# A change to a kernel

A Trainium2 kernel in Tile. Each change is traced through the code before it is run; then its result is given, and at the end why.

## The inputs

From the reference program:

~~~python
D_MODEL = 1024
BATCH = 1
SEQ = 512
DEPTH = 1
GM_W = 512
GM_GROUPS = 4
GM_CHUNK = 128
ML_H = 4
ML_DH = 128
ML_W = ML_H * ML_DH
ML_CHUNK = 64
CONV_K = 4
NSA_H = 8
NSA_G = 2
NSA_R = NSA_H // NSA_G
NSA_DH = 64
NSA_W = NSA_H * NSA_DH
NSA_KV = NSA_G * NSA_DH
NSA_NB = 3
CMP_BLOCK = 32
CMP_STRIDE = 16
SEL_BLOCK = 64
TOP_N = 8
WINDOW = 512
NSA_QC = 32
N_BRANCH = 3
D_FF = 4 * D_MODEL
EPS = 1e-6
NEG = -1e30
BIG = 1e4
F32 = jnp.float32
SPLIT_SIZES = (GM_W, GM_W, ML_W, ML_W, ML_W, ML_W, ML_H, ML_H, NSA_W, NSA_KV, NSA_KV, NSA_KV, NSA_KV, NSA_KV, NSA_KV, NSA_H * NSA_NB, D_MODEL, D_MODEL, D_MODEL)
P_TOTAL = sum(SPLIT_SIZES)
kernel_name = 'hybrid_gmlp_mlstm_nsa_block'
_first_inputs = setup_inputs
_narrow_inputs = setup_inputs
~~~

The reference program's inputs, by name, type and shape:

~~~text
x: float32 [1, 512, 1024]
c: float32 [1, 1024]
g_norm1: float32 [1, 1024]
g_norm2: float32 [1, 1024]
w_ada: float32 [1, 1024, 6144]
b_ada: float32 [1, 6144]
w_in: float32 [1, 1024, 7456]
gm_ln_g: float32 [1, 512]
gm_ln_b: float32 [1, 512]
gm_ws: float32 [1, 4, 128, 128]
gm_bs: float32 [1, 4, 128]
ml_conv_w: float32 [1, 4, 1024]
ml_conv_b: float32 [1, 1024]
ml_gate_b: float32 [1, 8]
ml_norm_g: float32 [1, 512]
nsa_pe_k: float32 [1, 32, 64]
nsa_pe_v: float32 [1, 32, 64]
nsa_phi_k1: float32 [1, 2048, 64]
nsa_phi_k2: float32 [1, 64, 64]
nsa_phi_v1: float32 [1, 2048, 64]
nsa_phi_v2: float32 [1, 64, 64]
w_up_a: float32 [1, 512, 1024]
w_up_b: float32 [1, 512, 1024]
w_up_c: float32 [1, 512, 1024]
w_out: float32 [1, 1024, 1024]
w_mlp1: float32 [1, 1024, 4096]
w_mlp2: float32 [1, 4096, 1024]
g_final: float32 [1024]
~~~

## The kernel

This version passes the check below. Parts that the changes do not touch are left out, as marked.

~~~python
from contextlib import ExitStack
import concourse.bass as bass
import concourse.tile as tile
from concourse import mybir
from concourse.masks import make_identity
from concourse._compat import with_exitstack
F32 = mybir.dt.float32
F32R = mybir.dt.float32r
AF = mybir.ActivationFunctionType
ALU = mybir.AluOpType
AX = mybir.AxisListType
P = 128
S = 512
D = 1024
KD = D // P
NT = S // P
FF = 4096
NF = FF // P
EPS = 1e-6
NEG = -1e33
GELU_C = 0.7978845608028654
GELU_A = 0.044715
ML_SCALE = 128.0 ** -0.5
FILL_AT = (2,3,4,4)
DVE_HI = True
SB_BUFS = 3
PRE_FILL = 16
SPLIT_SB = (0,1)
SLOPES = [2.0 ** (-(h + 1)) for h in range(8)]
V_C, V_G1, V_G2, V_SH1, V_SC1, V_SH2, V_SC2, V_CB, V_CW, V_PEK, V_PEV, V_LNG, V_LNB, V_NG, V_N = (
    0, 8, 16, 24, 32, 40, 48, 56, 64, 96, 128, 160, 164, 168, 172)
R_GB, R_BS = 0, 8
ZT_NKC, ZT_NVC, ZT_GU, ZT_MQK, ZT_SIG = 0, 1, 2, 6, 14
def boff(tb):
    return tb * (tb + 1) // 2 * P
def doff(sb):
    return [0, 512, 896, 1152][sb]
@with_exitstack
def trunk_kernel(ctx: ExitStack, tc: tile.TileContext, x, vecs, rows, late_rows, ada1, w_ada,
                 w_early, w_zt, w_tok, w_small, phi1, phi2, ws_t, w_up, w_out, w_m1, w_m2, out):
    nc = tc.nc
    V, A, G, T = nc.vector, nc.scalar, nc.gpsimd, nc.tensor
    const = ctx.enter_context(tc.tile_pool(name="const", bufs=1))
    stream = ctx.enter_context(tc.tile_pool(name="stream", bufs=2))
    small = ctx.enter_context(tc.tile_pool(name="small", bufs=2))
    psum = ctx.enter_context(tc.tile_pool(name="psum", bufs=2, space=bass.MemoryType.PSUM))
    work = ctx.enter_context(tc.tile_pool(name="work", bufs=1))
    nsa_scope, first_scope, win_scope, gm_scope, ml_scope = [ExitStack() for _ in range(5)]
    nsa = nsa_scope.enter_context(tc.tile_pool(name="nsa", bufs=1, reuse_waits="tile"))
    first = first_scope.enter_context(tc.tile_pool(name="first", bufs=1, reuse_waits="tile"))
    SLOTS = {"h": 16, "yc": 8, "kv": 20, "mr": 8}
    def page(tag, name, dt=F32, width=S):
        t = work.tile([P, 520 if tag == "kv" else S], dt, name=name, tag=tag, bufs=SLOTS[tag])
        return t[:, :width]
    def temp(pool, name, tag, bufs, dt=F32, width=S):
        return pool.tile([P, width], dt, name=name, tag=tag, bufs=bufs)
    def bank(tag, name):
        return psum.tile([P, 512], F32, name=name, tag=tag)
    def f(ap):
        return ap.bitcast(F32)
    def split(hi, lo, src, scale=None):
        if scale is None:
            A.copy(hi, src)
            V.tensor_tensor(lo, src, f(hi), op=ALU.subtract)
        else:
            A.activation(hi, src, AF.Copy, scale=scale)
            V.scalar_tensor_tensor(lo, src, scale, f(hi), op0=ALU.mult, op1=ALU.subtract)
    def load(src, cols):
        raw = stream.tile([P, D], F32, name="w_raw", tag="raw", bufs=3)
        nc.sync.dma_start(raw[:, :cols], src)
        return raw[:, :cols]
    def chunk(src, cols=D, pool_lo=False, dve_hi=False):
        raw = load(src, cols)
        hi = stream.tile([P, D], F32R, name="w_hi", tag="hi")[:, :cols]
        lo = stream.tile([P, D], F32R, name="w_lo", tag="lo")[:, :cols]
        V.tensor_copy(hi, raw) if dve_hi else A.copy(hi, raw)
        (G if pool_lo else V).tensor_tensor(lo, raw, f(hi), op=ALU.subtract)
        return hi, lo
    def mm3(ps, ah, al, bh, bl, first, last):
        T.matmul(ps, ah, bh, start=first, stop=False)
        T.matmul(ps, ah, bl, start=False, stop=False)
        T.matmul(ps, al, bh, start=False, stop=last)
    def rstd_of(ss, n, name, scale=1.0 / D):
        r = small.tile([P, n], F32, name=name)
        V.tensor_scalar(r, ss, scale, EPS, op0=ALU.mult, op1=ALU.add)
        G.tensor_tensor(r, r, mhalf[:, 0:r.shape[1]], op=ALU.pow)
        return r
    def tsl(tb):
        return slice(tb * P, (tb + 1) * P)
    vec = const.tile([P, V_N], F32, name="vec")
    nc.sync.dma_start(vec, vecs)
    xt = []
    for tb in range(NT):
        pr = []
        for hf in range(2):
            t = page("kv", "x_in")
            nc.sync.dma_start(t, x[tsl(tb), hf * 512:(hf + 1) * 512])
            pr.append(t)
        xt.append(pr)
    ident = const.tile([P, P], F32, name="ident")
    make_identity(nc, ident)
    mhalf = const.tile([P, 16], F32, name="mhalf")
    G.memset(mhalf, -0.5)
    ones = const.tile([P, P], F32, name="ones")
    V.memset(ones, 1.0)
    cond = const.tile([P, KD], F32, name="cond")
    cth = small.tile([P, KD], F32, name="cth")
    A.activation(cth, vec[:, V_C:V_C + 8], AF.Tanh, scale=0.5)
    V.scalar_tensor_tensor(cth, cth, 1.0, vec[:, V_C:V_C + 8], op0=ALU.add, op1=ALU.mult)
    V.tensor_scalar(cond, cth, 0.5, None, op0=ALU.mult)
    bsc1 = nsa.tile([P, 8], F32, name="bsc1")
    V.tensor_scalar(bsc1, vec[:, V_SC1:V_SC1 + 8], 1.0, None, op0=ALU.add)
    ss1 = small.tile([P, NT, 2], F32, name="ss1")
    xT = [first.tile([P, 4, S], F32, name=f"xT{hf}") for hf in range(2)]
    for tb in range(NT):
        for hf in range(2):
# ... lines 117 to 123 left out
            if hf == 0:
                A.activation(junk, xi, AF.Square, accum_out=ss1[:, tb, 0:1])
                V.tensor_copy(dst, src)
            else:
                V.scalar_tensor_tensor(junk, xi, 1.0, xi, op0=ALU.mult, op1=ALU.mult, accum_out=ss1[:, tb, 1:2])
                A.copy(dst, src)
    ssum = small.tile([P, NT], F32, name="ssum")
    V.tensor_tensor(ssum, ss1[:, :, 0], ss1[:, :, 1], op=ALU.add)
    r1 = rstd_of(ssum, NT, "r1")
    rb = first.tile([P, S], F32, name="rb")
    dg = first.tile([P, S], F32, name="dg")
    for tb in range(NT):
# ... lines 136 to 139 left out
    def early_mod(j):
        raws = []
        for q in range(4):
            raw = temp(first, "ada_raw", "ada", 8)
            nc.sync.dma_start(raw, ada1[j][:, q * 512:(q + 1) * 512])
            raws += [raw[:, 0:256], raw[:, 256:512]]
        ws_early[j] = chunk(w_early[j], 768, pool_lo=True)
        if j == 0:
            accs_[j] = [(w, cond[:, k:k + 1]) for k, w in enumerate(raws)]
            return
        acc = temp(first, "ada_acc", "acc", 2, width=D)
        prod = [acc[:, i * 256:(i + 1) * 256] for i in (1, 2, 3)]
        acc = acc[:, 0:256]
        for k, w in enumerate(raws):
            if k in (3, 5, 7):
                A.activation(prod[(k - 3) // 2], w, AF.Copy, scale=cond[:, k:k + 1])
            elif k == 0:
                V.tensor_scalar(acc, w, cond[:, 0:1], None, op0=ALU.mult)
            else:
                V.scalar_tensor_tensor(acc, w, cond[:, k:k + 1], acc, op0=ALU.mult, op1=ALU.add)
        G.tensor_tensor(prod[0], prod[0], prod[1], op=ALU.add)
        G.tensor_tensor(prod[0], prod[0], prod[2], op=ALU.add)
        V.tensor_tensor(acc, acc, prod[0], op=ALU.add)
        accs_[j] = [(acc, ones[:, 0:1])]
    def early_h(j):
        tp = bank("T", "ada_T")
        ts_ = accs_.pop(j)
        for i, (a, c_) in enumerate(ts_):
            for u in range(2):
                T.matmul(tp[:, u:u + 1], a[:, u * P:(u + 1) * P], c_, start=i == 0 and u == 0,
                         stop=i == len(ts_) - 1 and u == 1)
        if j == 0:
            rp = bank("T", "r_T")
            T.matmul(rp, ones, dg, start=True, stop=True)
            A.copy(rb, rp)
        ab = small.tile([P, 2], F32, name="ab")
# ... lines 176 to 180 left out
        A.activation(hi, h, AF.Identity, bias=ab[:, 1:2])
# ... lines 182 to 184 left out
    with tc.manual_schedule(engines={mybir.EngineType.PE}):
        early_mod(0)
        early_h(0)
        for j in range(KD):
            wh, wl = ws_early.pop(j)
            if j + 1 < KD:
                early_mod(j + 1)
            for i in range(6):
                T.matmul(early[i], wh[:, tsl(i)], hh[j], start=j == 0, stop=False)
            if j + 1 < KD:
                early_h(j + 1)
            for i in range(6):
                T.matmul(early[i], wh[:, tsl(i)], hl[j], start=False, stop=False)
                T.matmul(early[i], wl[:, tsl(i)], hh[j], start=False, stop=j == KD - 1)
    master = nsa.tile([P, 512], F32, name="master")
    G.iota(master, pattern=[[1, 512]], base=-384, channel_multiplier=-1, allow_small_or_imprecise_dtypes=True)
    G.affine_select(out=master, in_=master, pattern=[[-1, 512]], compare_op=ALU.is_ge, fill=NEG, base=384,
                    channel_multiplier=1)
    cmaster = nsa.tile([P, NT, 32], F32, name="cmaster")
    G.iota(cmaster, pattern=[[-128, NT], [16, 32]], base=0, channel_multiplier=-1,
           allow_small_or_imprecise_dtypes=True)
    G.tensor_scalar(cmaster, cmaster, 15.5, None, op0=ALU.add)
    G.affine_select(out=cmaster, in_=cmaster, pattern=[[128, NT], [-16, 32]], compare_op=ALU.is_ge, fill=NEG,
                    base=-31, channel_multiplier=1)
    flag = const.tile([P, 1], F32, name="flag")
    G.memset(flag, 1.0)
    G.affine_select(out=flag, in_=flag, pattern=[[0, 1]], compare_op=ALU.is_ge, fill=0.0, base=-31,
                    channel_multiplier=1)
    dmask = const.tile([P, P], F32, name="dmask")
    G.memset(dmask, 0.0)
    G.affine_select(out=dmask, in_=dmask, pattern=[[1, P]], compare_op=ALU.is_ge, fill=-NEG, base=0,
                    channel_multiplier=-1)
    p2 = nsa.tile([64, 192], F32, name="p2")
    nc.sync.dma_start(p2, phi2)
    gb = nsa.tile([P, 8], F32, name="gb")
    nc.sync.dma_start(gb, rows[R_GB:R_GB + 8].partition_broadcast(P))
    def zt(n, pool_lo=False, tag="mm"):
        wh, wl = chunk(w_zt[n], D, pool_lo)
        ps = bank(tag, "zt")
        for k in range(KD):
            mm3(ps, wh[:, tsl(k)], wl[:, tsl(k)], hh[k], hl[k], k == 0, k == KD - 1)
        return ps
    def ztok(n, evac, pool_lo=True):
        ps = [bank("mm", "ztok") for _ in range(2)]
        for c in range(2):
            wh, wl = chunk(w_tok[n * 2 + c], D, pool_lo)
            for tb in range(NT):
                o = ps[tb // 2][:, (tb % 2) * 256:(tb % 2) * 256 + 256]
                for kk in range(4):
                    k = 4 * c + kk
                    ws_ = slice(kk * 256, (kk + 1) * 256)
                    T.matmul(o, hh[k][:, tsl(tb)], wh[:, ws_], start=k == 0 and tb % 2 == 0, stop=False)
                    T.matmul(o, hl[k][:, tsl(tb)], wh[:, ws_], start=False, stop=False)
                    T.matmul(o, hh[k][:, tsl(tb)], wl[:, ws_], start=False, stop=k == KD - 1 and tb % 2 == 1)
            if c == 0:
                yield 1
        for tb in range(NT):
# ... lines 242 to 251 left out
    def evac_q(h):
        ps = early[h // 2]
        r = (h % 2) * 64
        o = 64 - r
        A.activation(Q2[h][r:r + 64, :], ps[r:r + 64, :], AF.Copy, scale=0.125)
        V.scalar_tensor_tensor(Q2[h][o:o + 64, :], ps[r:r + 64, :], 0.125, f(Q2[h][r:r + 64, :]), op0=ALU.mult,
                               op1=ALU.subtract)
    def evac_k(br, g):
        ps = early[4 + br]
        r = g * 64
        o = 64 - r
        A.copy(Khh[br, g][r:r + 64, :], ps[r:r + 64, :])
        A.copy(Khh[br, g][o:o + 64, :], ps[r:r + 64, :])
        V.tensor_tensor(Kll[br, g][r:r + 64, :], ps[r:r + 64, :], f(Khh[br, g][r:r + 64, :]), op=ALU.subtract)
        V.tensor_copy(Kll[br, g][o:o + 64, :], f(Kll[br, g][r:r + 64, :]))
# ... lines 267 to 272 left out
    kch = nsa.tile([P, 64], F32R, name="kch")
    kcl = nsa.tile([P, 64], F32R, name="kcl")
    wins = {}
    first_scope.close()
    cw = win_scope.enter_context(tc.tile_pool(name="cw", bufs=1, reuse_waits="tile"))
    def windows(n, ps, pe):
        w = temp(cw, "win", "win", 2, width=D).rearrange("p (m g c) -> p m g c", m=16, g=2)
        G.memset(w[:, :, :, 31:32], 0.0)
        for g in range(2):
            r = g * 64
            for p_ in range(2):
                for half in range(2):
                    src = ps[r:r + 64, :].rearrange("d (c m p) -> d p m c", m=8, p=2)[
                        :, p_, :, half:half + 31]
                    pev = vec[r:r + 64, pe:pe + 32].rearrange("d (m p) -> d p m", p=2)[
                        :, p_, half * 8:half * 8 + 8].unsqueeze(2).to_broadcast([64, 8, 31])
                    V.tensor_tensor(w[p_ * 64:p_ * 64 + 64, half * 8:half * 8 + 8, g, 0:31], src, pev, op=ALU.add)
        wins[n] = halves("win_r", w.rearrange("p m g c -> p m (g c)"), V)
    def halves(name, src, eng):
        t = temp(cw, name, name, 2, F32R, width=2 * D).rearrange("p (m s c) -> p m s c", m=16, s=2)
        A.copy(t[:, :, 0, :], src)
        eng.tensor_tensor(t[:, :, 1, :], src, f(t[:, :, 0, :]), op=ALU.subtract)
        return t
    phis = []
    def compress(n):
# ... lines 298 to 301 left out
        hs = small.tile([64, 64], F32, name="c_hid")
        t1 = small.tile([64, 64], F32, name="c_t1")
# ... lines 304 to 306 left out
        V.tensor_tensor(t1, hs, hs, op=ALU.mult)
        V.tensor_scalar(t1, t1, GELU_A, 1.0, op0=ALU.mult, op1=ALU.add)
        V.tensor_tensor(t1, t1, hs, op=ALU.mult)
        A.activation(t1, t1, AF.Tanh, scale=GELU_C)
        V.scalar_tensor_tensor(t1, t1, 1.0, hs, op0=ALU.add, op1=ALU.mult)
        V.tensor_scalar(hs, t1, 0.5, None, op0=ALU.mult)
        if n == 0:
            kp = bank("S", "kcmp")
            T.matmul(kp[:, :64], p2[:, 0:128], hs, start=True, stop=True)
            split(kch, kcl, kp[:, :64])
            return
        for g in range(2):
            hr = small.tile([64, 4, 32], F32, name="c_rep")
# ... lines 320 to 322 left out
            vv = nsa.tile([P, 128], F32R, name=f"vc{g}")
# ... lines 324 to 330 left out
    V32 = [nsa.tile([P, 2, 2, 128], F32, name=f"v32_{tb}") for tb in range(NT)]
    mg = const.tile([P, NT, 8], F32, name="mg")
    gate = const.tile([P, NT, 24], F32, name="gate")
    gv3 = gate.rearrange("p t (h b) -> p t h b", b=3)
    sm = [bank(t, "sm") for t in ("mm", "mm", "acc", "acc")]
    for c, (k0, k1) in enumerate(((0, 3), (3, 6), (6, 8))):
        wh, wl = chunk(w_small[:, k0 * 288:k1 * 288], (k1 - k0) * 288, pool_lo=True)
        for tb in range(NT):
            for k in range(k0, k1):
                ws_ = slice((k - k0) * 288, (k - k0 + 1) * 288)
                T.matmul(sm[tb][:, :288], hh[k][:, tsl(tb)], wh[:, ws_], start=k == 0, stop=False)
                T.matmul(sm[tb][:, :288], hl[k][:, tsl(tb)], wh[:, ws_], start=False, stop=False)
                T.matmul(sm[tb][:, :288], hh[k][:, tsl(tb)], wl[:, ws_], start=False, stop=k == KD - 1)
    for tb in range(NT):
        src = sm[tb][:, 0:256].rearrange("p (b g e) -> p b g e", b=2, g=2)
# ... lines 346 to 348 left out
        V.tensor_tensor(mg[:, tb, :], sm[tb][:, 256:264], gb, op=ALU.add)
        A.activation(gate[:, tb, :], sm[tb][:, 264:288], AF.Tanh, scale=0.5)
    V.tensor_scalar(gate, gate, 1.0, 0.5, op0=ALU.add, op1=ALU.mult)
    V.tensor_scalar(gv3[:, 0, :, 0], gv3[:, 0, :, 0], flag, None, op0=ALU.mult)
# ... lines 353 to 355 left out
    def cmp_scores(g):
# ... lines 357 to 368 left out
        V.tensor_tensor(cs, sp, cb, op=ALU.add)
        yield
        c3 = cs.rearrange("p (n c) -> p n c", c=32)
        cm = small.tile([P, 16], F32, name="cmx")
        V.tensor_reduce(cm, c3, axis=AX.X, op=ALU.max)
        V.tensor_tensor(c3, c3, cm.unsqueeze(2).to_broadcast([P, 16, 32]), op=ALU.subtract)
# ... lines 375 to 377 left out
        V.tensor_reduce(cm, c3, axis=AX.X, op=ALU.add)
        V.reciprocal(cm, cm)
        cg = small.tile([P, 16], F32, name="cgate")
        V.tensor_tensor(cg.rearrange("p (t r) -> p t r", t=4), cm.rearrange("p (t r) -> p t r", t=4),
                        gv3[:, :, g * 4:(g + 1) * 4, 0], op=ALU.mult)
        V.tensor_tensor(c3, c3, cg.unsqueeze(2).to_broadcast([P, 16, 32]), op=ALU.mult)
        yield
        tp = bank("T", "cT")
        for tb in range(NT):
# ... lines 387 to 392 left out
    def scores(n, tb):
        h, br = divmod(n, 2)
        if tb == 0:
# ... lines 396 to 398 left out
            mx = small.tile([P, NT], F32, name="mx", bufs=3)
            sums = small.tile([P, NT], F32, name="sums", bufs=3)
# ... lines 401 to 407 left out
        V.tensor_tensor_reduce(out=sb_[:, boff(tb):boff(tb) + n_], in0=sp[:, :n_], in1=bias_of[h][:, 512 - n_:],
                               scale=1.0, scalar=-3e38, op0=ALU.add, op1=ALU.max, accum_out=mx[:, tb:tb + 1])
        if tb == NT - 1:
            V.tensor_scalar(mx, mx, -1.0, None, op0=ALU.mult)
    def exps(n, tb):
        sb_, mx, sums = step_[n]
        b = sb_[:, boff(tb):boff(tb) + (tb + 1) * P]
        A.activation(b, b, AF.Exp, bias=mx[:, tb:tb + 1], accum_out=sums[:, tb:tb + 1])
    def scale(n, t0, t1):
        h, br = divmod(n, 2)
        sb_, _, sums = step_[n]
        V.reciprocal(sums[:, t0:t1], sums[:, t0:t1])
        V.tensor_tensor(sums[:, t0:t1], sums[:, t0:t1], gv3[:, t0:t1, h, br + 1], op=ALU.mult)
        for tb in range(t0, t1):
            b = sb_[:, boff(tb):boff(tb) + (tb + 1) * P]
            V.tensor_scalar(b, b, sums[:, tb:tb + 1], None, op0=ALU.mult)
    pts_ = {}
    def turn(n, sb):
# ... lines 426 to 428 left out
        for tb in range(sb, NT):
            T.transpose(tp[:, tsl(tb)], sb_[:, boff(tb) + c0:boff(tb) + c0 + P], ident)
        if sb in SPLIT_SB:
            ph, pl = temp(att, "pt_hi", "pt", 8, F32R), temp(att, "pt_lo", "pt", 8, F32R)
            split(ph[:, c0:], pl[:, c0:], tp[:, c0:])
            pts_[n, sb] = (ph, pl)
        else:
            pt = temp(att, "pt", "pt", 8)
            A.copy(pt[:, c0:], tp[:, c0:])
            pts_[n, sb] = (pt,)
    def apply(n, sb):
        h, br = divmod(n, 2)
        g, r = divmod(h, 4)
        if br == 0 and sb == 0:
            pr = slice(r * 32, r * 32 + 32)
            accs[h] = bank("acc", "pv")
            T.matmul(accs[h], vc[g][pr, :], pc[g][0][pr, :], start=True, stop=False)
            T.matmul(accs[h], vc[g][pr, :], pc[g][1][pr, :], start=False, stop=False)
        acc = accs[h]
        c0 = sb * P
        last = br == 1 and sb == NT - 1
        t = pts_.pop((n, sb))
        vv = (V2 if len(t) == 2 else V32)[sb][:, br, g, :]
        for p_ in t:
            T.matmul(acc[:, c0:], vv, p_[:, c0:], start=False, stop=last and p_ is t[-1])
        if not last:
            return
        i = h // 2
        if h % 2 == 0:
# ... lines 458 to 470 left out
    def evac_gv(half):
        def ev(tb, ps):
            if half == 0:
                gvr[tb] = page("mr", "gv")
            A.copy(gvr[tb][:, half * 256:half * 256 + 256], ps)
        return ev
    def gelu2(ts):
        tmp = [temp(gm, "g_tmp", "tmp", 6) for _ in ts]
        for t, u in zip(ts, tmp):
            A.activation(u, t, AF.Square)
        for t, u in zip(ts, tmp):
            V.tensor_scalar(u, u, GELU_A, 1.0, op0=ALU.mult, op1=ALU.add)
        for t, u in zip(ts, tmp):
            V.tensor_tensor(u, u, t, op=ALU.mult)
            A.activation(u, u, AF.Tanh, scale=GELU_C)
        for t, u in zip(ts, tmp):
            V.scalar_tensor_tensor(t, u, 1.0, t, op0=ALU.add, op1=ALU.mult)
    def gmlp():
# ... lines 489 to 492 left out
        st = small.tile([P, NT, 2], F32, name="gst")
        for tb in range(NT):
            s6 = small.tile([P, 6], F32, name="g_s6", bufs=4)
            V.bn_stats(s6, gvr[tb])
            V.bn_aggr(st[:, tb, :], s6)
        rs = rstd_of(st[:, :, 1], NT, "g_rs", scale=0.25)
        V.tensor_scalar(rs, rs, 0.5, None, op0=ALU.mult)
        yield
        vh, vl = [], []
        for tb in range(NT):
# ... lines 503 to 507 left out
        for g in range(4):
# ... lines 509 to 517 left out
            yah[g], yal[g] = page("mr", "ya_hi", F32R), page("mr", "ya_lo", F32R)
            split(yah[g], yal[g], y, scale=0.5)
            yield
    bias_t = const.tile([P, 10, 4], F32, name="d_bias")
    em = const.tile([P, NT, 4], F32, name="em")
    mprow = const.tile([4, S], F32, name="mprow")
    def mlstm_gates():
        lf, e, u, w = [small.tile([P, NT, 4], F32, name=f"lf{i}", bufs=1) for i in range(4)]
        fg = mg[:, :, 4:8]
        V.tensor_scalar(e, fg, -1.0, None, op0=ALU.mult)
        V.tensor_tensor(e, e, fg, op=ALU.min)
        A.activation(e, e, AF.Exp)
        V.tensor_scalar(u, e, 1.0, None, op0=ALU.add)
        V.tensor_scalar(w, u, -1.0, None, op0=ALU.add)
        V.tensor_tensor(w, e, w, op=ALU.subtract)
        V.reciprocal(lf, u)
        V.tensor_tensor(w, w, lf, op=ALU.mult)
        A.activation(u, u, AF.Ln)
        V.tensor_tensor(u, u, w, op=ALU.add)
        V.scalar_tensor_tensor(lf, fg, 0.0, u, op0=ALU.min, op1=ALU.subtract)
        def row(name):
            return temp(gm, name, "row", 4)[:4, :]
        lfr, ir, br = row("lfr"), row("ir"), row("br")
        for dst, src in ((lfr, lf), (ir, mg)):
# ... lines 542 to 545 left out
        for tb in range(NT):
# ... lines 547 to 549 left out
        V.tensor_tensor(mprow, mr, br, op=ALU.subtract)
        yield
        tq = bank("T", "gT2")
        for tb in range(NT):
# ... lines 554 to 556 left out
        V.tensor_tensor(cur, ir, br, op=ALU.subtract)
# ... lines 558 to 567 left out
        V.tensor_copy(bias_t.rearrange("p n h -> p (n h)"), tq[:, :40])
        A.activation(em.rearrange("p t h -> p (t h)"), tq[:, 40:56], AF.Exp, scale=-1.0)
        yield
    mvh = [None] * 4
    mvl = [None] * 4
    og = [None] * 4
    nums = [None] * 4
    den = const.tile([P, NT, 4], F32, name="den")
    qk = {}
    ready = set()
    def evac_mv(half):
        def ev(tb, ps):
            if half == 0:
                mvh[tb] = page("kv", "mv_hi", F32R, 520).rearrange("p (h e) -> p h e", h=4)
                mvl[tb] = page("kv", "mv_lo", F32R)
            hs = slice(2 * half, 2 * half + 2)
            split(mvh[tb][:, hs, 0:128], mvl[tb][:, half * 256:half * 256 + 256].rearrange("p (h e) -> p h e", h=2),
                  ps.rearrange("p (h e) -> p h e", h=2))
            A.copy(mvh[tb][:, hs, 128:130], onez[:, 0:2].unsqueeze(1).to_broadcast([P, 2, 2]))
        return ev
    def evac_og(half):
        def ev(tb, ps):
            if half == 0:
                og[tb] = temp(post, "og", "og", 4)
            o = og[tb][:, half * 256:half * 256 + 256]
            A.activation(o, ps, AF.Tanh, scale=0.5)
        return ev
    def conv(i, ps):
        y = temp(ml_, "conv_y", "cy", 2)
        cw = lambda j: vec[:, V_CW + j * 8 + i:V_CW + j * 8 + i + 1]
        A.activation(y, ps, AF.Identity, scale=cw(3), bias=vec[:, V_CB + i:V_CB + i + 1])
        for d in range(1, 4):
            V.scalar_tensor_tensor(y[:, d:], ps[:, :S - d], cw(3 - d), y[:, d:], op0=ALU.mult, op1=ALU.add)
        th = temp(ml_, "conv_t", "ct", 1)
        A.activation(th, y, AF.Tanh, scale=0.5)
        V.scalar_tensor_tensor(y, th, 1.0, y, op0=ALU.add, op1=ALU.mult)
        if i >= 4:
            V.tensor_scalar(y, y, 0.5, ML_SCALE, op0=ALU.mult, op1=ALU.mult)
        qk[i] = (page("kv", "qk_hi", F32R), page("kv", "qk_lo", F32R))
        split(*qk[i], y, scale=0.5 if i < 4 else None)
    pts = {}
    def head_weights(h):
# ... lines 610 to 616 left out
        for sb in range(NT):
            for tb in range(sb, NT):
                src = md if tb == sb else mp
                o = doff(sb) + (tb - sb) * P
                n = base[tb - sb] + sb
                A.activation(d[:, o:o + P], src[:, tsl(tb)], AF.Exp, scale=-1.0, bias=bias_t[:, n, h:h + 1])
        ph, pl = temp(ml_, "p_hi", "p_hi", 2, F32R, width=1280), temp(ml_, "p_lo", "p_lo", 2, F32R, width=1280)
        (qh, ql), (kh, kl) = qk[h], qk[4 + h]
        for sb in range(NT):
            c0 = sb * P
            sp = bank("S", "S")
            mm3(sp[:, c0:], kh[:, tsl(sb)], kl[:, tsl(sb)], qh[:, c0:], ql[:, c0:], True, True)
            ds = slice(doff(sb), doff(sb) + S - c0)
            V.tensor_tensor(d[:, ds], sp[:, c0:], d[:, ds], op=ALU.mult)
            split(ph[:, ds], pl[:, ds], d[:, ds])
            pts[h, sb] = (ph[:, ds], pl[:, ds], c0)
    def head_values(h):
        for tp_ in range(2):
            ac = bank("acc", "mpv")
            for u in range(2):
                tb = tp_ * 2 + u
                o = ac[:, u * 130:u * 130 + 130]
                for sb in range(tb + 1):
                    ph, pl, c0 = pts[h, sb]
                    ts_ = slice(tb * P - c0, (tb + 1) * P - c0)
                    ph, pl = ph[:, ts_], pl[:, ts_]
                    T.matmul(o, ph, mvh[sb][:, h, :], start=sb == 0, stop=False)
                    T.matmul(o[:, :128], ph, mvl[sb][:, tsl(h)], start=False, stop=False)
                    T.matmul(o, pl, mvh[sb][:, h, :], start=False, stop=sb == tb)
            for u in range(2):
                tb = tp_ * 2 + u
                if nums[tb] is None:
                    nums[tb] = page("kv", "num")
                A.copy(nums[tb][:, tsl(h)], ac[:, u * 130:u * 130 + 128])
# ... lines 651 to 653 left out
    mst = const.tile([P, NT, 4, 2], F32, name="m_st")
    def head_stats(h):
        for tb in range(NT):
            s6 = small.tile([P, 6], F32, name="m_s6", bufs=4)
            V.bn_stats(s6, nums[tb][:, tsl(h)])
            V.bn_aggr(mst[:, tb, h, :], s6)
    def chain(*gens):
        for g_ in gens:
            yield from g_
    def mlstm_out():
        r = small.tile([P, NT, 4], F32, name="m_r", bufs=1)
        v = small.tile([P, NT, 4], F32, name="m_v", bufs=1)
        V.tensor_scalar(r, den, -1.0, None, op0=ALU.mult)
        V.tensor_tensor(r, r, den, op=ALU.max)
        V.tensor_tensor(r, r, em, op=ALU.max)
        V.reciprocal(r, r)
        V.tensor_tensor(v, mst[:, :, :, 1], r, op=ALU.mult)
        V.tensor_tensor(v, v, r, op=ALU.mult)
        V.tensor_scalar(v, v, EPS, None, op0=ALU.add)
        G.tensor_tensor(v.rearrange("p t h -> p (t h)"), v.rearrange("p t h -> p (t h)"), mhalf, op=ALU.pow)
        V.tensor_tensor(r, r, v, op=ALU.mult)
        yield
        for tb in range(NT):
            for h in range(4):
                V.tensor_scalar(nums[tb][:, tsl(h)], nums[tb][:, tsl(h)], mst[:, tb, h, 0:1], r[:, tb, h:h + 1],
                                op0=ALU.subtract, op1=ALU.mult)
            V.scalar_tensor_tensor(nums[tb], og[tb], 1.0, nums[tb], op0=ALU.add, op1=ALU.mult)
        yield
        for i in range(4):
# ... lines 683 to 685 left out
            ybh[i], ybl[i] = page("kv", "yb_hi", F32R), page("kv", "yb_lo", F32R)
            split(ybh[i], ybl[i], tp, scale=ngh[:, i:i + 1])
            if i == 1:
                yield
# ... lines 690 to 692 left out
    def merge(b, yh, yl, pool_lo=True):
        for jp in range(4):
            sig = []
            for u in range(2):
                ps = zt(ZT_SIG + b * 8 + 2 * jp + u, pool_lo)
                s_ = temp(post, "sig", "sig", 2)
                A.activation(s_, ps, AF.Tanh, scale=0.5)
                sig.append(s_)
                yield 1
            wh, wl = chunk(w_up[b][jp], D, pool_lo)
            for u in range(2):
                j = 2 * jp + u
                ps = bank("mm", "up")
                for k in range(4):
                    mm3(ps, wh[:, tsl(u * 4 + k)], wl[:, tsl(u * 4 + k)], yh[k], yl[k], k == 0, k == 3)
                if macc[j] is None:
                    macc[j] = temp(post, "merged", "m", 8)
                    V.scalar_tensor_tensor(macc[j], sig[u], 1.0, ps, op0=ALU.add, op1=ALU.mult)
                else:
                    V.scalar_tensor_tensor(sig[u], sig[u], 1.0, ps, op0=ALU.add, op1=ALU.mult)
                    V.tensor_tensor(macc[j], macc[j], sig[u], op=ALU.add)
                if b == 1:
                    t_ = "yc" if j < 4 else "mr"
                    mh[j], ml[j] = page(t_, "merged_hi", F32R), page(t_, "merged_lo", F32R)
                    split(mh[j], ml[j], macc[j], scale=0.5)
            yield 1
    def early_fill():
        units = [("t", 0), ("t", 1), ("t", 2), ("t", 3)] + [("z", g) for g in range(4)] + [
            ("t", 4), ("t", 5), ("t", 6), ("t", 7)]
        def prep(u):
            return chunk(w_tok[u[1]] if u[0] == "t" else w_zt[ZT_GU + u[1]], D, True, DVE_HI)
        nxt = prep(units[0])
        for m, (kind, i) in enumerate(units):
            wh, wl = nxt
            if m + 1 < len(units):
                nxt = prep(units[m + 1])
            if kind == "z":
                ps = bank("mm", "zt")
                for k in range(KD):
                    mm3(ps, wh[:, tsl(k)], wl[:, tsl(k)], hh[k], hl[k], k == 0, k == KD - 1)
                    if k < KD - 1:
                        yield
# ... lines 735 to 741 left out
            for tb in range(NT):
                o = ps[tb // 2][:, (tb % 2) * 256:(tb % 2) * 256 + 256]
                for kk in range(4):
                    k = 4 * c + kk
                    ws_ = slice(kk * 256, (kk + 1) * 256)
                    T.matmul(o, hh[k][:, tsl(tb)], wh[:, ws_], start=k == 0 and tb % 2 == 0, stop=False)
                    T.matmul(o, hl[k][:, tsl(tb)], wh[:, ws_], start=False, stop=False)
                    T.matmul(o, hh[k][:, tsl(tb)], wl[:, ws_], start=False, stop=k == KD - 1 and tb % 2 == 1)
                    if kk == 1 or (kk == 3 and (c == 0 or tb % 2 == 0)):
                        yield
                if c == 1 and tb % 2 == 1:
                    ev = (evac_gv(0), evac_gv(1), evac_mv(0), evac_mv(1))[n]
                    for t_ in (tb - 1, tb):
                        ev(t_, ps[t_ // 2][:, (t_ % 2) * 256:(t_ % 2) * 256 + 256])
                    yield
    def fill_og():
        for half in range(2):
            yield from ztok(4 + half, evac_og(half))
    def run(gen, n=1):
        for _ in range(n):
            next(gen, None)
    onez = const.tile([P, 2], F32, name="onez")
# ... lines 764 to 771 left out
    att = nsa_scope.enter_context(tc.tile_pool(name="att", bufs=1, reuse_waits="tile"))
    for _ in cmp_scores(0):
        pass
    NS = 16
    cmp1 = cmp_scores(1)
    left = 96 - PRE_FILL
    E_ = mybir.EngineType
    with tc.manual_schedule(engines={E_.PE, E_.Activation, E_.DVE}):
        done = 0
        for n in range(NS + 2):
            for i in range(4):
# ... lines 783 to 788 left out
                k = (n * 4 + FILL_AT[i]) * left // (4 * (NS + 2))
                if n >= 2 and i > 0:
                    turn(n - 2, i)
                if n >= 3 and i == 0:
                    apply(n - 3, 3)
                run(fill, k - done)
                done = k
                if n >= 2 and i == 0:
                    turn(n - 2, i)
                if n >= 2 and i > 0:
                    apply(n - 2, i - 1)
                if 1 <= n <= NS and i >= 2:
                    scale(n - 1, 2 * i - 4, 2 * i - 2)
                if n in (6, 7):
                    run(cmp1)
# ... lines 804 to 807 left out
    post = ctx.enter_context(tc.tile_pool(name="post", bufs=1, reuse_waits="tile"))
    gm = gm_scope.enter_context(tc.tile_pool(name="gm", bufs=1, reuse_waits="tile"))
    ngh = const.tile([P, 4], F32, name="ngh")
    V.tensor_scalar(ngh, vec[:, V_NG:V_NG + 4], 0.5, None, op0=ALU.mult)
    bsr = gm.tile([P, 512], F32, name="bsr")
    nc.sync.dma_start(bsr, rows[R_BS:R_BS + 512].partition_broadcast(P))
    wst = temp(gm, "wst", "tmp", 6)
    nc.sync.dma_start(wst, ws_t)
    G.affine_select(out=wst.rearrange("p (g t) -> p g t", g=4), in_=wst.rearrange("p (g t) -> p g t", g=4),
                    pattern=[[0, 4], [1, P]], compare_op=ALU.is_ge, fill=0.0, base=0, channel_multiplier=-1)
    wsh = gm.tile([P, 512], F32R, name="wsh")
    wsl = gm.tile([P, 512], F32R, name="wsl")
    wp = bank("T", "ws_sum")
    T.matmul(wp, ones, wst, start=True, stop=True)
# ... lines 822 to 830 left out
    ml_ = ml_scope.enter_context(tc.tile_pool(name="ml", bufs=1, reuse_waits="tile"))
# ... lines 832 to 854 left out
    late = ctx.enter_context(tc.tile_pool(name="late", bufs=1, reuse_waits="tile"))
    def ada_acc(piece):
        acc = [late.tile([P, S], F32, name="ada2", tag="ada2", bufs=2) for _ in range(2)]
        for k in range(KD):
# ... lines 859 to 861 left out
            else:
                raw = late.tile([P, D], F32, name="ada_raw", tag="araw", bufs=2)
                nc.sync.dma_start(raw, src)
            for hf in range(2):
                w = raw[:, hf * 512:(hf + 1) * 512]
                if k == 0:
                    V.tensor_scalar(acc[hf], w, cond[:, 0:1], None, op0=ALU.mult)
                else:
                    V.scalar_tensor_tensor(acc[hf], w, cond[:, k:k + 1], acc[hf], op0=ALU.mult, op1=ALU.add)
            if k < KD - 1:
                yield None
        yield acc
    gts_ = {}
    def ada_bcast(piece, row):
        for acc in ada_acc(piece):
            if acc is None:
                yield
        res = []
        for hf in range(2):
            r = page("kv", "ab2") if row > 2 else late.tile([P, S], F32, name="gt", tag="gt", bufs=2)
            nc.sync.dma_start(r, late_rows[row * D + hf * 512:row * D + (hf + 1) * 512].partition_broadcast(P))
            tp = bank("T", "ada_b")
            T.matmul(tp, ones, acc[hf], start=True, stop=True)
            V.tensor_tensor(r, r, tp, op=ALU.add)
            res.append(r)
        gts_[row] = res
        yield
    def modulation():
        yield from ada_bcast(2, 0)
        yield from ada_bcast(3, 3)
        g2 = []
        for hf in range(2):
            g2.append(page("kv", "g2"))
            nc.sync.dma_start(g2[hf], late_rows[5 * D + hf * 512:5 * D + (hf + 1) * 512].partition_broadcast(P))
        yield from ada_bcast(4, 4)
        for r, g in zip(gts_[4], g2):
            V.scalar_tensor_tensor(r, r, 1.0, g, op0=ALU.add, op1=ALU.mult)
    mod = modulation()
    for _ in merge(1, ybh, ybl):
        run(mod, 2)
    for _ in mod:
        pass
    x1 = [[page("h", "x1") for _ in range(2)] for _ in range(NT)]
    for tb in range(NT):
        for hf in range(2):
            nc.sync.dma_start(x1[tb][hf], x[tsl(tb), hf * 512:(hf + 1) * 512])
    def lm(name, dt):
        return temp(post, name, "m", 8, dt)
    def lw(name, dt):
        return temp(late, name, "w", 8, dt)
    def lkv(name, dt):
        return page("kv", name, dt)
    def tok_gemm(chunks, ah, al, finish, tags, held=None, between=None):
        ps = [bank(t, "tok") for t in tags]
        n = len(chunks)
        nh = len(held) // 4 if held else 0
        def step(tb, k, wh, wl):
            T.matmul(ps[tb], ah[k][:, tsl(tb)], wh, start=k == 0, stop=False)
            T.matmul(ps[tb], al[k][:, tsl(tb)], wh, start=False, stop=False)
            T.matmul(ps[tb], ah[k][:, tsl(tb)], wl, start=False, stop=k == 2 * n - 1)
        for c in range(n - nh):
            wh, wl = chunk(chunks[c])
            for tb in range(NT):
                for kk in range(2):
                    ws_ = slice(kk * 512, (kk + 1) * 512)
                    step(tb, 2 * c + kk, wh[:, ws_], wl[:, ws_])
        wk = {}
        for c in range(n - nh, n):
            raw = load(chunks[c], D)
            for kk in range(2):
                wh, wl = [held.pop(0)(n_, F32R) for n_ in ("wk_hi", "wk_lo")]
                split(wh, wl, raw[:, kk * 512:(kk + 1) * 512])
                wk[2 * c + kk] = (wh, wl)
        for tb in range(NT):
            for k in sorted(wk):
                if between is not None:
                    between(tb, k)
                step(tb, k, *wk[k])
            finish(tb, ps[tb])
    def add_out(hf, gt, ss=None, then=None):
        def fin(tb, ps):
            t = temp(post, "o_tmp", "sig", 2)
            V.tensor_tensor(t, ps, gt[hf], op=ALU.mult)
            V.tensor_tensor(x1[tb][hf], x1[tb][hf], t, op=ALU.add)
            if ss is not None:
                A.activation(t, x1[tb][hf], AF.Square, accum_out=ss[:, tb, hf:hf + 1])
            if then is not None:
                then(tb)
        return fin
    ss2 = small.tile([P, NT, 2], F32, name="ss2")
    hh2 = [page("kv", "h2_hi", F32R) for _ in range(KD)]
    hl2 = [page("kv", "h2_lo", F32R) for _ in range(KD)]
    def rstd_block(ss, tb, name):
        s_ = small.tile([P, 1], F32, name=name + "s", bufs=4)
        V.tensor_tensor(s_, ss[:, tb, 0:1], ss[:, tb, 1:2], op=ALU.add)
        r = small.tile([P, 1], F32, name=name, bufs=4)
        V.tensor_scalar(r, s_, 1.0 / D, EPS, op0=ALU.mult, op1=ALU.add)
        G.tensor_tensor(r, r, mhalf[:, 0:r.shape[1]], op=ALU.pow)
        return r
    xa = [None] * NT
    hs = {}
    def scaled(tb):
        xa[tb] = page("h", "x1_g2")
        G.tensor_tensor(xa[tb], x1[tb][0], gts_[4][0], op=ALU.mult)
    def norm2(tb):
        t1 = temp(post, "xn", "og", 4)
        V.tensor_tensor(t1, x1[tb][1], gts_[4][1], op=ALU.mult)
        r = rstd_block(ss2, tb, "r2")
        for hf, t in enumerate((xa[tb], t1)):
            V.scalar_tensor_tensor(t, t, r, gts_[3][hf], op0=ALU.mult, op1=ALU.add)
            hs[tb, hf] = t
    def norm2_t(tb):
        for hf in range(2):
            tp = bank("T", "x_T")
            for q in range(4):
                T.transpose(tp[:, tsl(q)], hs[tb, hf][:, tsl(q)], ident)
            h = temp(late, "h_tmp", "ht", 2)
            A.copy(h, tp)
            for q in range(4):
                j = hf * 4 + q
                split(hh2[j][:, tsl(tb)], hl2[j][:, tsl(tb)], h[:, tsl(q)])
    gt1 = gts_[0]
    tok_gemm([w_out[c] for c in range(4)], mh, ml, add_out(0, gt1, ss2, scaled), ("mm", "mm", "S", "S"))
    first_m1 = []
    def m1_half(half):
        cs = slice(half * 256, half * 256 + 256)
        for n in range(2):
            if half == 0:
                first_m1.append((*chunk(w_m1[n]), bank("S", "m1")))
            wh, wl, ps = first_m1[n]
            for k in range(KD):
                mm3(ps[:, cs], wh[:, tsl(k)], wl[:, tsl(k)], hh2[k][:, cs], hl2[k][:, cs],
                    half == 0 and k == 0, half == 1 and k == KD - 1)
    def woven(tb, k):
        if (tb, k) in X_AT:
            norm2_t(X_AT.index((tb, k)))
    X_AT = ((2, 4), (3, 1))
    with tc.manual_schedule(engines={mybir.EngineType.PE}):
        tok_gemm([w_out[4 + c] for c in range(4)], mh, ml, add_out(1, gt1, ss2, norm2), ("acc", "acc", "mm", "mm"),
                 [lm] * 8 + [lw] * 8, woven)
        norm2_t(2)
        m1_half(0)
        norm2_t(3)
        m1_half(1)
    ss3 = small.tile([P, NT, 2], F32, name="ss3")
    gfin = [page("h", "gfin") for _ in range(2)]
    for hf in range(2):
        nc.sync.dma_start(gfin[hf], late_rows[2 * D + hf * 512:2 * D + (hf + 1) * 512].partition_broadcast(P))
    mod = ada_bcast(5, 1)
    def final(tb):
        r = rstd_block(ss3, tb, "r3")
        for hf in range(2):
            V.scalar_tensor_tensor(x1[tb][hf], x1[tb][hf], r, gfin[hf], op0=ALU.mult, op1=ALU.mult)
            nc.sync.dma_start(out[tsl(tb), hf * 512:(hf + 1) * 512], x1[tb][hf])
    def relu2(n, ps):
        mk = (lm, lw, lambda n_, d_: page("yc", n_, d_), lambda n_, d_: page("mr", n_, d_))[n // 4]
        a, b = mk("f_hi", F32R), mk("f_lo", F32R)
        t = temp(post, "relu", "og", 4)
        A.activation(t, ps, AF.Relu)
        V.tensor_tensor(t, t, t, op=ALU.mult)
        split(a, b, t)
        fh.append(a)
        fl.append(b)
    for part in range(2):
        fh, fl = [], []
        for n in range(NF // 2):
            if part == 0 and n < 2:
                ps = first_m1[n][2]
            else:
                wh, wl = chunk(w_m1[part * (NF // 2) + n])
                ps = bank(("mm", "S")[n % 2], "m1")
                for k in range(KD):
                    mm3(ps, wh[:, tsl(k)], wl[:, tsl(k)], hh2[k], hl2[k], k == 0, k == KD - 1)
            relu2(n, ps)
            if n > 2:
                next(mod, None)
        gt2 = gts_[1]
        for hf in range(2):
            base = (part * 2 + hf) * 8
            last = part == 1 and hf == 1
            tok_gemm([w_m2[base + c] for c in range(8)], fh, fl,
                     add_out(hf, gt2, ss3 if part else None, final if last else None),
                     ("acc", "acc", "T", "T") if hf == 0 else ("mm", "mm", "S", "S"),
                     [lkv] * 16 if last else None)
def _layout(inp):
    import numpy as np
    i = {k: np.ascontiguousarray(np.asarray(v)) for k, v in inp.items()}
    def cols(v):
        return v.reshape(-1, P).T
    def tiles_t(w):
        k, n = w.shape
        return w.reshape(k // P, P, n // P, P).transpose(2, 1, 0, 3).reshape(n // P, P, k)
    def tiles_k(w):
        k, n = w.shape
        return w.reshape(k // 256, 2, P, n // 512, 512).transpose(3, 0, 2, 1, 4).reshape(-1, P, 1024)
    b = i["b_ada"][0].reshape(6, D)
    pe = [np.concatenate([i[n][0].T] * 2, axis=0) for n in ("nsa_pe_k", "nsa_pe_v")]
    vecs = np.concatenate([
        cols(i["c"][0]), cols(i["g_norm1"][0]), cols(i["g_norm2"][0]), cols(b[0]), cols(b[1]), cols(b[3]), cols(b[4]),
        cols(i["ml_conv_b"][0]), *[cols(i["ml_conv_w"][0, j]) for j in range(4)], *pe,
        cols(i["gm_ln_g"][0]), cols(i["gm_ln_b"][0]), cols(i["ml_norm_g"][0])], axis=1)
    rows = np.concatenate([i["ml_gate_b"][0], i["gm_bs"][0].reshape(-1)])
    late = np.concatenate([b[2], b[5], i["g_final"], b[3], b[4], i["g_norm2"][0]])
    wa = i["w_ada"][0]
    ada1 = wa[:, :2 * D].reshape(KD, P, 2, KD, P).transpose(3, 1, 0, 2, 4).reshape(KD, P, 2 * D)
    w = i["w_in"][0]
    o = {}
    at = 0
    for n, s in (("gu", 512), ("gv", 512), ("mq", 512), ("mk", 512), ("mv", 512), ("mo", 512), ("mi", 4), ("mf", 4),
                 ("nq", 512), ("nkc", 128), ("nvc", 128), ("nks", 128), ("nvs", 128), ("nkw", 128), ("nvw", 128),
                 ("ng", 24), ("ga", 1024), ("gb", 1024), ("gc", 1024)):
        o[n] = w[:, at:at + s]
        at += s
    w_early = np.concatenate([o["nq"], o["nks"], o["nkw"]], axis=1).reshape(KD, P, 768)
    w_zt = tiles_t(np.concatenate([o["nkc"], o["nvc"], o["gu"], o["mq"], o["mk"], o["ga"], o["gb"], o["gc"]], axis=1))
    w_tok = np.concatenate([o["gv"], o["mv"], o["mo"]], axis=1)
    w_tok = w_tok.reshape(2, 4, P, 6, 256).transpose(3, 0, 2, 1, 4).reshape(12, P, D)
    w_small = np.concatenate([o["nvs"], o["nvw"], o["mi"], o["mf"], o["ng"]], axis=1)
    w_small = w_small.reshape(KD, P, 288).transpose(1, 0, 2).reshape(P, KD * 288)
    phi1 = np.stack([i[n][0].reshape(16, P, 64).transpose(1, 0, 2).reshape(P, D)
                     for n in ("nsa_phi_k1", "nsa_phi_v1")])
    phi2 = np.concatenate([i["nsa_phi_k2"][0], i["nsa_phi_k2"][0], i["nsa_phi_v2"][0]], axis=1)
    ws_t = i["gm_ws"][0].transpose(2, 0, 1).reshape(P, 512)
    ups = np.stack([i[n][0].reshape(4, P, 4, 2, P).transpose(2, 1, 3, 0, 4).reshape(4, P, D)
                    for n in ("w_up_a", "w_up_b", "w_up_c")])
    m2 = i["w_mlp2"][0]
    w_m2 = np.concatenate([tiles_k(m2[:FF // 2]), tiles_k(m2[FF // 2:])])
    return {
        "x": i["x"][0], "vecs": vecs, "rows": rows, "late_rows": late, "ada1": ada1, "w_ada": wa,
        "w_early": w_early, "w_zt": w_zt, "w_tok": w_tok, "w_small": w_small, "phi1": phi1, "phi2": phi2,
        "ws_t": ws_t, "w_up": ups, "w_out": tiles_k(i["w_out"][0]), "w_m1": tiles_t(i["w_mlp1"][0]), "w_m2": w_m2,
    }
def kernel(**inputs):
# ... lines 1095 to 1100 left out
    for name, a in packed.items():
        a = np.ascontiguousarray(a)
        arrays[f"in_{name}"] = a
        args.append(nc.dram_tensor(f"in_{name}", a.shape, mybir.dt.from_np(a.dtype), kind="ExternalInput").ap())
    args.append(nc.dram_tensor("out_0", (S, D), F32, kind="ExternalOutput").ap())
    with tile.TileContext(nc, schedule_with_timeline_sim=True) as tc:
        trunk_kernel(tc, *args)
    r = run_bass_kernel_spmd(nc, [arrays], core_ids=[0])
    return r.results[0]["out_0"].reshape(1, S, D)
~~~

## The check

Each version is built for the chip and then run in the instruction-level simulator with its race detector on. The run must end, and the outputs must be finite and agree with the reference within bounds. A version can fail by a data race, a semaphore race, a deadlock, NaN or inf, wrong values, a read of memory that it has not written, or a refusal by the build. The simulator fills memory that was never written with NaN and refuses most reads of bytes that still belong to an earlier tile. Tile gives a tile its slot at its first write; tiles of one tag take their slots in the order in which the code first writes them, while other ready work may be reordered; a deadlock over slots is found when the kernel is built.

## Change 1, to the kernel above

~~~diff
--- before.py
+++ after.py
@@ -911,14 +911,16 @@
         return temp(late, name, "w", 8, dt)
     def lkv(name, dt):
         return page("kv", name, dt)
-    def tok_gemm(chunks, ah, al, finish, tags, held=None, between=None):
+    def tok_gemm(chunks, ah, al, finish, tags, held=None, between=None, tail=None):
         ps = [bank(t, "tok") for t in tags]
         n = len(chunks)
         nh = len(held) // 4 if held else 0
+        def mm3t(p_, ah_, al_, wh, wl, k):
+            T.matmul(p_, ah_, wh, start=k == 0, stop=False)
+            T.matmul(p_, al_, wh, start=False, stop=False)
+            T.matmul(p_, ah_, wl, start=False, stop=k == 2 * n - 1)
         def step(tb, k, wh, wl):
-            T.matmul(ps[tb], ah[k][:, tsl(tb)], wh, start=k == 0, stop=False)
-            T.matmul(ps[tb], al[k][:, tsl(tb)], wh, start=False, stop=False)
-            T.matmul(ps[tb], ah[k][:, tsl(tb)], wl, start=False, stop=k == 2 * n - 1)
+            mm3t(ps[tb], ah[k][:, tsl(tb)], al[k][:, tsl(tb)], wh, wl, k)
         for c in range(n - nh):
             wh, wl = chunk(chunks[c])
             for tb in range(NT):
@@ -933,6 +935,15 @@
                 split(wh, wl, raw[:, kk * 512:(kk + 1) * 512])
                 wk[2 * c + kk] = (wh, wl)
         for tb in range(NT):
+            if tail is not None and tb == NT - 1:
+                for u in range(2):
+                    us = slice(u * 256, u * 256 + 256)
+                    pu = ps[tb] if u == 0 else bank(tail[0], "tok")
+                    for k in sorted(wk):
+                        wh, wl = wk[k]
+                        mm3t(pu[:, us], ah[k][:, tsl(tb)], al[k][:, tsl(tb)], wh[:, us], wl[:, us], k)
+                    tail[1](pu, u, us)
+                continue
             for k in sorted(wk):
                 if between is not None:
                     between(tb, k)
@@ -1013,6 +1024,32 @@
         for hf in range(2):
             V.scalar_tensor_tensor(x1[tb][hf], x1[tb][hf], r, gfin[hf], op0=ALU.mult, op1=ALU.mult)
             nc.sync.dma_start(out[tsl(tb), hf * 512:(hf + 1) * 512], x1[tb][hf])
+    sst = small.tile([P, 2], F32, name="sst")
+    xg = {}
+    def final_half(ps, u, us):
+        tb = NT - 1
+        if u == 0:
+            xg[0] = temp(post, "o_g", "og", 4)
+            G.tensor_tensor(xg[0], x1[tb][0], gfin[0], op=ALU.mult)
+            xg[1] = temp(post, "o_g", "og", 4)
+        t = temp(post, "o_tmp", "sig", 2)
+        xs = x1[tb][1][:, us]
+        V.tensor_tensor(t[:, us], ps[:, us], gts_[1][1][:, us], op=ALU.mult)
+        V.tensor_tensor(xs, xs, t[:, us], op=ALU.add)
+        A.activation(t[:, us], xs, AF.Square, accum_out=sst[:, u:u + 1])
+        if u == 0:
+            V.tensor_tensor(ss3[:, tb, 0:1], ss3[:, tb, 0:1], sst[:, 0:1], op=ALU.add)
+            G.tensor_tensor(xg[1][:, us], xs, gfin[1][:, us], op=ALU.mult)
+            return
+        V.tensor_tensor(ss3[:, tb, 1:2], ss3[:, tb, 0:1], sst[:, 1:2], op=ALU.add)
+        r = small.tile([P, 1], F32, name="r4")
+        V.tensor_scalar(r, ss3[:, tb, 1:2], 1.0 / D, EPS, op0=ALU.mult, op1=ALU.add)
+        V.tensor_tensor(xg[1][:, us], xs, gfin[1][:, us], op=ALU.mult)
+        G.tensor_tensor(r, r, mhalf[:, 0:1], op=ALU.pow)
+        A.activation(xg[0], xg[0], AF.Copy, scale=r)
+        nc.sync.dma_start(out[tsl(tb), 0:512], xg[0])
+        V.tensor_scalar(xg[1], xg[1], r, None, op0=ALU.mult)
+        nc.sync.dma_start(out[tsl(tb), 512:D], xg[1])
     def relu2(n, ps):
         mk = (lm, lw, lambda n_, d_: page("yc", n_, d_), lambda n_, d_: page("mr", n_, d_))[n // 4]
         a, b = mk("f_hi", F32R), mk("f_lo", F32R)
@@ -1042,7 +1079,7 @@
             tok_gemm([w_m2[base + c] for c in range(8)], fh, fl,
                      add_out(hf, gt2, ss3 if part else None, final if last else None),
                      ("acc", "acc", "T", "T") if hf == 0 else ("mm", "mm", "S", "S"),
-                     [lkv] * 16 if last else None)
+                     [lkv] * 16 if last else None, tail=("T", final_half) if last else None)
 def _layout(inp):
     import numpy as np
     i = {k: np.ascontiguousarray(np.asarray(v)) for k, v in inp.items()}
~~~

### Trace

1. Hunks in the diff's order.
   - `tok_gemm` gains `tail=None`. `step` now delegates to `mm3t(p_, ah_, al_, wh, wl, k)`, with flags `start=k == 0` and `stop=k == 2 * n - 1`. It touches the `ps` banks.
   - In the final `for tb` loop, a tail branch runs for `tb == NT - 1`. It has two column halves `us`: the first in `ps[tb]`, the second in `bank(tail[0], "tok")`. It calls `tail[1]` and then `continue`.
   - New `sst` [P,2] in `small`, dict `xg`, and `final_half`. The latter uses `post` tags `og` and `sig`, `small` tag `r4`, `x1[3]`, `ss3`, `gfin`, and two output DMAs.
   - The last call passes `tail=("T", final_half)` only when `last`.

2. Does `mm3t` reproduce the old `step`? The old lines were `T.matmul(ps[tb], ah[k][:, tsl(tb)], wh, start=k == 0, stop=False)`, then `al` with `wh`, then `ah` with `wl` and the stop. `step` now passes the same slices in the same order. `n` is assigned before any call. Other calls leave `tail` as `None`, so they are unchanged.

3. The trips of the last call. `chunks` has 8 entries, so n = 8 and k runs 0 to 15. `[lkv] * 16` gives `nh = len(held) // 4` = 4. The list comprehension pops two entries per kk, hence four per chunk, and 16 entries last exactly four chunks.
   - The first loop, `for c in range(n - nh)`, covers c = 0..3, that is k = 0..7. It runs for every tb, with `wh[:, ws_]` 512 columns wide.
   - At c = 0, kk = 0, tb = 3, `step(3, 0, ...)` writes `ps[3]` columns 0:512 with start set. At c = 3, kk = 1 it adds k = 7 there.
   - The second loop fills `wk` for c = 4..7, so `sorted(wk)` is 8, 9, ..., 15.
   - For tb = 0, 1, 2 the old path runs over k = 8..15 and calls `finish`.

4. The tail's first half, u = 0: `pu` is `ps[3]` and `us` is 0:256. The first trip is k = 8 with start false, a middle trip is k = 12, and the last is k = 15 with stop on the `wl` matmul. Columns 0:256 already hold k = 0..7 and their written bits are set by the k = 0 matmul. So they end with all 16 terms. `final_half(ps[3], 0, 0:256)` reads exactly these columns, and this half is right.

5. The tail's second half, u = 1: `pu = ps[tb] if u == 0 else bank(tail[0], "tok")` gives a fresh tile of tag `T`. Who writes k = 0..7 for columns 256:512 into that tile? The only code that issues k < 8 is the chunk loop, and it wrote them to `ps[3]`, the S bank. The tail loop `for k in sorted(wk)` starts at 8. No line copies `ps[3][:, 256:512]` over, and `final_half` reads only its argument `ps[:, us]`. So half of the 2048 contraction rows of this part (k = 0..7, 1024 of them) never reach the value read.

6. Which flag opens the group in the new T bank? `start=k == 0` with k = 8 is false, and it stays false through k = 15. The Trainium skill (PSUM) states that a group whose first matmul lacks `first_mm` accumulates onto what lies in PSUM where an earlier matmul left the bit set, and overwrites where it is clear.
   - The preceding call, part 1 with hf = 0, uses tags `("acc", "acc", "T", "T")`. It takes both T slots for tb = 2 and tb = 3, writing all 512 columns from a start at k = 0.
   - No later T user is printed between: `ada_bcast(5, 1)` is advanced in the m1 loop, and its result is already read as `gts_[1]`.
   - Those bits therefore remain set, and the new matmuls add to an old MLP sum for columns 256:512 of the hf = 0 half.

7. Size of the error. For tokens 384 to 511, columns 768:1024, the MLP contribution lacks eight k-blocks and carries a stale sum from another output half. Those bytes are finite, because earlier matmuls wrote them. `V.tensor_tensor(t[:, us], ps[:, us], gts_[1][1][:, us], op=ALU.mult)` passes this into `xs`. The `Square` then puts it into `sst[:, 1:2]`, so `r` is off for all 1024 columns of these rows too. This is no rounding matter.

8. Could it be met as a forbidden read instead? The accumulation is internal to the matmul, whose T operand is an output. It writes columns 256:512 under the new tile, and `final_half` reads only those columns. The engine's read therefore finds bytes owned by the new tile. Whether the adding matmul itself counts as a read of an earlier tile's data is not settled by any printed line, so this remains a second possibility.

9. Does the new `T` slot wait for ever? The tag has two slots, held by `ps[2]` and `ps[3]` of the hf = 0 call. Both are evacuated by `add_out(0, ...)` before the last call's tail needs one. The release depends on nothing later, so no cycle arises.

10. `xg` and tag `og` (4 slots). `xg[0]` is first written by `G.tensor_tensor(xg[0], x1[tb][0], gfin[0], op=ALU.mult)`, then `xg[1]` by its left half at u = 0. The `og` tenants just before are `relu2` temps, dead after `split`. `xg[1]` columns 256:512 are written by the `V.tensor_tensor` before the full-width `V.tensor_scalar`. All bytes are written before the DMA.

11. `ss3` and `sst`. `ss3[:, 3, 0:1]` comes from the hf = 0 call of part 1. `sst[:, 0:1]` is written by the u = 0 `Square` and read straight after. `ss3[:, 3, 1:2]` is formed at u = 1 as the sum of everything, and `r` uses it alone. The bookkeeping is consistent.

12. Operands. GpSimd sees `x1`, `gfin`, `xg`, `r` and `mhalf`, all in SBUF. Each VectorE instruction takes at most one PSUM input. The `Copy` with scale `r` uses a [P,1] operand in the form already used with `scale=cond[:, k:k + 1]`. Tile tracks the x1 and PSUM dependences across engines. The small tiles add a few hundred bytes at most.

13. Weighing. Steps 5 and 6 hold on every schedule: the second half omits k = 0..7, and its bank is never started. Had the bits been clear, the values would still be incomplete. The expected failure is a finite mismatch in the last 128 rows, with a refusal of the stale accumulation as the lesser alternative.

Verdict before the run: it gives wrong values (chance of passing: 3 in 100).

### Result

The version read memory that it had not written, or went out of bounds.

~~~text
RuntimeError: Attempt to read data for psum tensor tok_8485 (id: 359) accessed memory that's potentially conflicting with
  - tok_7919 (line 58, id: 353)
~~~

## Trying a fix

Steps 5 and 6 found this. `tok_8485` is likely the tail's fresh `T` bank and `tok_7919`, made by `bank` at line 58, its earlier tenant; the unstarted sum at k = 8 reads the latter's data. The second half needs its own bank from k = 0.

~~~diff
--- before.py
+++ after.py
@@ -916,4 +916,5 @@
         n = len(chunks)
         nh = len(held) // 4 if held else 0
+        pt = (ps[-1], bank(tail[0], "tok")) if tail is not None else None
         def mm3t(p_, ah_, al_, wh, wl, k):
             T.matmul(p_, ah_, wh, start=k == 0, stop=False)
@@ -921,4 +922,9 @@
             T.matmul(p_, ah_, wl, start=False, stop=k == 2 * n - 1)
         def step(tb, k, wh, wl):
+            if pt is not None and tb == NT - 1:
+                for u in range(2):
+                    us = slice(u * 256, u * 256 + 256)
+                    mm3t(pt[u][:, us], ah[k][:, tsl(tb)], al[k][:, tsl(tb)], wh[:, us], wl[:, us], k)
+                return
             mm3t(ps[tb], ah[k][:, tsl(tb)], al[k][:, tsl(tb)], wh, wl, k)
         for c in range(n - nh):
@@ -939,5 +945,5 @@
                 for u in range(2):
                     us = slice(u * 256, u * 256 + 256)
-                    pu = ps[tb] if u == 0 else bank(tail[0], "tok")
+                    pu = pt[u]
                     for k in sorted(wk):
                         wh, wl = wk[k]
~~~

Each half now starts at k = 0 in its own bank and receives all 16 terms, so neither accumulates over an earlier tenant. The extra `T` tile is first written sooner, but its slot needs only the evacuation of the preceding call, which waits for nothing later. No bank is added to the pool. The remaining risk is a fault in `final_half`, whose sums and writes appear complete when recounted. Chance of passing: 92 in 100.

The patched version passed the check.

The run confirms that starting both halves at k = 0 removes the refusal and gives outputs within bounds; the patched version was not run on a chip. The patch cures the fault and keeps the separate bank for the second half. It gives up the late claim of that `T` bank, now taken in the chunk loop, and issues six matmuls of 256 columns in place of three of 512 for tb = 3 at each k from 0 to 7.

## Why change 1 failed

The deciding rule is in the Trainium skill (PSUM): a group whose first matmul lacks `first_mm` adds onto old data where the bit is set. The refusal of such a read is the checker's rule. Before the change, the k = 0 matmul in `step` started each bank that the later k added to. A chip would be harmed: stale sums are added silently, and k = 0..7 stays absent from the second half whatever the bits hold.

The trace in hindsight. Steps 5 and 6 found the cause; step 8 went wrong on how it shows: "The accumulation is internal to the matmul, whose T operand is an output." It treated an accumulating matmul as no read, then left the point open. Step 6 had already stated that with the bit set the old contents are added, which requires reading them. The printed check says that the simulator "refuses most reads of bytes that still belong to an earlier tile". Together these put the refusal at the first k = 8 matmul into the new tile, before any comparison of outputs, so step 13's ranking was reversed.

The second fault, the k = 0..7 terms missing from the second half (step 5), would give wrong values by itself; the patched version does not have it.

To carry over. When a change moves part of an accumulation into a fresh PSUM tile, check that the first matmul into that tile has start set, and that every k reaches it. A non-starting matmul over an earlier tile's columns counts as a read of that tile, and is refused before any value is compared, where the written bits are still set. Where a starting matmul has since cleared them, as for the second 256 columns of a bank in `ztok`, it overwrites instead.
